# A change to a kernel

A Trainium2 kernel in Tile. Each change is traced through the code before it is run; then its result is given, and at the end why.

## The inputs

From the reference program:

~~~python
D_MODEL = 1024
BATCH = 1
SEQ = 1024
DEPTH = 1
SSM_HEADDIM = 64
SSM_HEADS = 16
SSM_INNER = SSM_HEADS * SSM_HEADDIM
SSM_GROUPS = 2
SSM_HPG = SSM_HEADS // SSM_GROUPS
SSM_STATE = 64
CONV_K = 4
CHUNK = 128
CONV_DIM = SSM_INNER + 2 * SSM_GROUPS * SSM_STATE
ATT_HEADS = 8
ATT_HEADDIM = 128
ATT_INNER = ATT_HEADS * ATT_HEADDIM
Q_BLOCK = 128
N_BRANCHES = 2
EPS = 1e-6
IN_SPLITS = (SSM_INNER, CONV_DIM, SSM_HEADS, ATT_INNER, ATT_INNER, ATT_INNER, ATT_INNER, ATT_HEADS, N_BRANCHES * D_MODEL)
IN_COLS = int(sum(IN_SPLITS))
kernel_name = "hybrid_ssd_fox_gated_block"
_drawn_inputs = setup_inputs
def setup_inputs(seed: int = 0) -> dict:
    key = jax.random.key(seed)
    ks = jax.random.split(key, 20)
    d = D_MODEL
    x = jax.random.normal(ks[0], (BATCH, SEQ, d), jnp.float32)
    c = jax.random.normal(ks[1], (BATCH, d), jnp.float32)
    w_ada = jax.random.normal(ks[2], (d, 3 * d), jnp.float32) * d ** -0.5 * 0.5
    b_ada = jax.random.normal(ks[3], (3 * d,), jnp.float32) * 0.01
    norm_w = 1.0 + 0.05 * jax.random.normal(ks[4], (d,), jnp.float32)
    w_in = jax.random.normal(ks[5], (d, IN_COLS), jnp.float32) * d ** -0.5
    conv_w = jax.random.normal(ks[6], (CONV_K, CONV_DIM), jnp.float32) * 0.5
    conv_b = jax.random.normal(ks[7], (CONV_DIM,), jnp.float32) * 0.02
    dt0 = jnp.exp(jax.random.uniform(ks[8], (SSM_HEADS,), jnp.float32, np.log(1e-3), np.log(1e-1)))
    dt_bias = dt0 + jnp.log(-jnp.expm1(-dt0))
    a_log = jnp.log(jax.random.uniform(ks[9], (SSM_HEADS,), jnp.float32, 1.0, 16.0))
    d_skip = 1.0 + 0.1 * jax.random.normal(ks[10], (SSM_HEADS,), jnp.float32)
    ssm_norm_w = 1.0 + 0.05 * jax.random.normal(ks[11], (SSM_INNER,), jnp.float32)
    b_f = jnp.linspace(1.0, 6.0, ATT_HEADS, dtype=jnp.float32) + 0.1 * jax.random.normal(ks[12], (ATT_HEADS,), jnp.float32)
    b_gate = jax.random.normal(ks[13], (N_BRANCHES * d,), jnp.float32) * 0.01
    w_proj_ssm = jax.random.normal(ks[14], (SSM_INNER, d), jnp.float32) * SSM_INNER ** -0.5
    w_proj_att = jax.random.normal(ks[15], (ATT_INNER, d), jnp.float32) * ATT_INNER ** -0.5
    w_out = jax.random.normal(ks[16], (d, d), jnp.float32) * d ** -0.5
    final_norm_w = 1.0 + 0.05 * jax.random.normal(ks[17], (d,), jnp.float32)
    return {"x": x, "c": c, "w_ada": w_ada, "b_ada": b_ada, "norm_w": norm_w, "w_in": w_in,
            "conv_w": conv_w, "conv_b": conv_b, "dt_bias": dt_bias, "a_log": a_log, "d_skip": d_skip,
            "ssm_norm_w": ssm_norm_w, "b_f": b_f, "b_gate": b_gate, "w_proj_ssm": w_proj_ssm,
            "w_proj_att": w_proj_att, "w_out": w_out, "final_norm_w": final_norm_w}
def setup_inputs(seed=0):
    import zlib
    import numpy as np
    out = dict(_drawn_inputs(seed))
    spreads = {}
    factors = {'b_ada': 8.0,
     'norm_w': 4.486,
     'conv_b': 28.644,
     'd_skip': 200.0,
     'ssm_norm_w': 19.803,
     'b_gate': 32.01}
    for name, (base, spread) in spreads.items():
        noise = np.random.default_rng([zlib.crc32(name.encode()), seed]).standard_normal(out[name].shape)
        drawn = base * np.exp(spread * noise) if base else spread * noise
        out[name] = __import__('jax').numpy.asarray(drawn.astype(out[name].dtype))
    for name, factor in factors.items():
        out[name] = (out[name] * factor).astype(out[name].dtype)
    return out
~~~

## The kernel

This version passes the check below. Parts that the changes do not touch are left out, as marked.

~~~python
from contextlib import ExitStack
import numpy as np
import concourse.bass as bass
import concourse.tile as tile
from concourse import mybir
from concourse.masks import make_identity
F32 = mybir.dt.float32
F32R = mybir.dt.float32r
AF = mybir.ActivationFunctionType
ALU = mybir.AluOpType
PSUM = bass.MemoryType.PSUM
DRAM = bass.MemoryType.DRAM
P = 128
S = 1024
D = 1024
NK = 8
NC = 8
SH = 16
AH = 8
EPS = 1e-6
QSCALE = 128 ** -0.5
BIG = 3.0e38
WU = 560
Z0, XB0, Q0, K0, ZA0, G0 = 0, 8, 18, 26, 34, 42
FIRST = (G0, G0 + 1, G0 + 2)
SPILL = (("q", 0), ("k", 0), ("k", 2), ("k", 4), ("q", 7), ("k", 7))
SB = (3, 4, 3)
HCLOSE = 6
FILL = [[0], [1, 2], [3, 4, 5], [6, 7, 8]]
PAIRS = [(G0 + 4, G0 + 5), (XB0 + 8, XB0 + 9), (G0 + 6, G0 + 7), (XB0, XB0 + 1), (Z0, Z0 + 1), (XB0 + 2, XB0 + 3),
         (Z0 + 2, Z0 + 3), (XB0 + 4, XB0 + 5), (G0 + 8, G0 + 9), (XB0 + 6, XB0 + 7), (G0 + 10, G0 + 11)]
PAIRS += [(Z0 + j, Z0 + j + 1) for j in (4, 6)] + [(ZA0 + j, ZA0 + j + 1) for j in (0, 2, 4, 6)]
PAIRS += [(G0 + 12, G0 + 13), (G0 + 14, G0 + 15)]
R_C, R_SHIFT, R_SCALE, R_NW, R_SNW, R_BG, R_CB, R_CW = 0, 8, 16, 24, 32, 40, 56, 66
NROWS = 106
def build(ctx, tc, t):
    nc = tc.nc
    V, A, G, PE, SP = nc.vector, nc.scalar, nc.gpsimd, nc.tensor, nc.sync
    const = ctx.enter_context(tc.tile_pool(name="const", bufs=1))
    wp = ctx.enter_context(tc.tile_pool(name="wp", bufs=1))
    evp = ctx.enter_context(tc.tile_pool(name="evp", bufs=1))
    dram = ctx.enter_context(tc.tile_pool(name="dram", bufs=1, space=DRAM))
    mmp = ctx.enter_context(tc.tile_pool(name="mmp", bufs=3, space=PSUM))
    def f32(ap):
        return ap.bitcast(F32)
    def ev(name):
        return evp.tile([P, 1028], F32, tag="ev", bufs=4, name=name)
    def unit(src, n):
        raw = raw_tile()
        SP.dma_start(out=raw[:, :n], in_=src)
        return split(raw, hi_tile(), lo_tile(), n)
    def raw_tile():
        return wp.tile([P, WU], F32, tag="wr", bufs=4, name="wr")
    def hi_tile():
        return wp.tile([P, WU], F32R, tag="wh", bufs=5, name="wh")
    def lo_tile():
        return wp.tile([P, WU], F32R, tag="wl", bufs=5, name="wl")
    def split(raw, hi, lo, n, eng=G):
        A.copy(out=hi[:, :n], in_=raw[:, :n])
        eng.tensor_tensor(out=lo[:, :n], in0=raw[:, :n], in1=f32(hi[:, :n]), op=ALU.subtract)
        return hi, lo
    def mm_tile():
        return mmp.tile([P, 512], F32, tag="mm", name="mm")
    def c_half(hf, units, xh, xl, ps):
        hs = slice(hf * 512, (hf + 1) * 512)
        for k in range(8):
            hi, lo = units[k // 4]
            cs = slice((k % 4) * P, (k % 4 + 1) * P)
            PE.matmul(ps, lhsT=hi[:, cs], rhs=xh[k][:, hs], start=(k == 0), stop=False)
            PE.matmul(ps, lhsT=hi[:, cs], rhs=xl[k][:, hs], start=False, stop=False)
            PE.matmul(ps, lhsT=lo[:, cs], rhs=xh[k][:, hs], start=False, stop=(k == 7))
    def c_slab(src, slab, xh, xl, evac):
        units = [unit(src[slab, u], 512) for u in range(2)]
        for hf in range(2):
            ps = mm_tile()
            c_half(hf, units, xh, xl, ps)
            evac(slice(hf * 512, (hf + 1) * 512), ps)
    def t_slab(srcs, n, xh, xl, evac, per=None):
        us = [unit(s, 2 * n) for s in srcs]
        per = per or 512 // n
        st = 512 // per
        for tb0 in range(0, 8, per):
            ps = mm_tile()
            for i in range(per):
                ts = slice((tb0 + i) * P, (tb0 + i + 1) * P)
                o = ps[:, i * st:i * st + n]
                for k in range(8):
                    hi, lo = us[k // 2]
                    cs = slice((k % 2) * n, (k % 2 + 1) * n)
                    PE.matmul(o, lhsT=xh[k][:, ts], rhs=hi[:, cs], start=(k == 0), stop=False)
                    PE.matmul(o, lhsT=xh[k][:, ts], rhs=lo[:, cs], start=False, stop=False)
                    PE.matmul(o, lhsT=xl[k][:, ts], rhs=hi[:, cs], start=False, stop=(k == 7))
            evac(tb0, ps.rearrange("p (i c) -> p i c", i=per))
    ident = const.tile([P, P], F32, name="ident")
    make_identity(nc, ident)
    ones = const.tile([P, P], F32, name="ones")
    V.memset(ones, 1.0)
    tri = const.tile([P, P], F32, name="tri")
    G.affine_select(out=tri, in_=ones, pattern=[[1, P]], channel_multiplier=-1, base=0,
                    compare_op=ALU.is_ge, fill=0.0)
    mhalf = const.tile([P, 8], F32, name="mhalf")
    V.memset(mhalf, -0.5)
    cols = const.tile([P, NROWS], F32, name="cols")
    hb = const.tile([P, 40], F32, name="hb")
    dskip = const.tile([P, 8], F32, name="dskip")
    f_scr = dram.tile([64, P], F32, name="f_scr")
    a_scr = dram.tile([P, P], F32, name="a_scr")
    e_scr = dram.tile([P, P], F32, name="e_scr")
    r_scr = dram.tile([8, P], F32, name="r_scr")
    o_scr = [dram.tile([P, S], F32, name=f"o_scr{h}") for h in range(AH)]
    g_scr = [dram.tile([P, S], F32, name=f"g_scr{j}") for j in range(16)]
    z_scr = [dram.tile([P, S], F32, name=f"z_scr{j}") for j in range(8)]
    za_scr = [dram.tile([P, S], F32, name=f"za_scr{j}") for j in range(8)]
    x_scr = [dram.tile([P, S], F32, name=f"x_scr{j}") for j in range(10)]
    u_scr = [dram.tile([P, S], F32, name=f"u_scr{j}") for j in range(8)]
    qk_scr = {(n, h): dram.tile([P, S], F32, name=f"{n}_scr{h}") for n, h in SPILL}
    v_scr = [[dram.tile([P, 4, 256], F32, name=f"v_scr{j}_{g}") for g in range(2)] for j in range(4)]
    hctx = ExitStack()
    hpool = hctx.enter_context(tc.tile_pool(name="hpool", bufs=1))
    hh = [hpool.tile([P, S], F32R, name=f"hh{k}") for k in range(NK)]
    hl = [hpool.tile([P, S], F32R, name=f"hl{k}") for k in range(NK)]
    def gate_out(j):
        gt = ev("gt")
        def evac(hs, ps):
            A.activation(out=gt[:, hs], in_=ps, func=AF.Tanh, scale=0.5, bias=cols[:, R_BG + j:R_BG + j + 1])
        return evac, lambda: SP.dma_start(out=g_scr[j], in_=gt[:, :S])
    with tc.tile_pool(name="st", bufs=1, side="right") as st, \
            tc.tile_pool(name="stp", bufs=1, space=PSUM) as stp:
        vrow = st.tile([NROWS, P], F32, name="vrow")
        SP.dma_start(out=vrow, in_=t["vecs"])
        xts, was, uraw = {}, {}, {}
        def load_x(*tbs):
            for tb in tbs:
                xts[tb] = st.tile([P, D], F32, tag="xt", bufs=8, name="xt")
                SP.dma_start(out=xts[tb], in_=t["x"][tb * P:(tb + 1) * P, :])
        def load_ada(g):
            was[g] = st.tile([P, 8, 256], F32, tag="wa", bufs=5, name="wa")
            was["last"] = SP.dma_start(out=was[g], in_=t["w_ada"][g])
        def load_unit(slab, u):
            uraw[slab, u] = raw_tile()
            SP.dma_start(out=uraw[slab, u][:, :512], in_=t["w_c"][slab, u])
# ... lines 142 to 152 left out
        for g in range(4, 8):
            load_ada(g)
        SP.dma_start(out=hb, in_=t["heads"].broadcast_to([P, 40]))
        dsb = st.tile([P, 16], F32, name="dsb")
        SP.dma_start(out=dsb, in_=t["d_skip"].broadcast_to([P, 16]))
        vps = stp.tile([P, 512], F32, tag="tp", bufs=1, name="tp")
        PE.transpose(out=vps[:, :NROWS], in_=vrow, identity=ident[:NROWS, :NROWS])
        V.tensor_copy(out=cols, in_=vps[:, :NROWS])
        V.tensor_scalar(out=cols[:, R_CB:NROWS], in0=cols[:, R_CB:NROWS], scalar1=0.5, scalar2=None, op0=ALU.mult)
        V.tensor_scalar(out=cols[:, R_BG:R_BG + 16], in0=cols[:, R_BG:R_BG + 16], scalar1=0.5, scalar2=None,
                        op0=ALU.mult)
        V.tensor_scalar(out=cols[:, R_SCALE:R_SCALE + 8], in0=cols[:, R_SCALE:R_SCALE + 8], scalar1=1.0, scalar2=None,
                        op0=ALU.add)
        tc_ = st.tile([P, 8], F32, name="tc_")
        A.activation(out=tc_, in_=cols[:, 0:8], func=AF.Tanh, scale=0.5)
        V.scalar_tensor_tensor(out=tc_, in0=tc_, scalar=1.0, in1=cols[:, 0:8], op0=ALU.add, op1=ALU.mult)
        V.tensor_scalar(out=cols[:, 0:8], in0=tc_, scalar1=0.5, scalar2=None, op0=ALU.mult)
        dv = dsb.rearrange("p (j two) -> p j two", two=2)
        V.tensor_copy(out=dskip[0:64], in_=dv[0:64, :, 0])
        V.tensor_copy(out=dskip[64:128], in_=dv[64:128, :, 1])
        ss = st.tile([P, 8], F32, name="ss")
        for tb in range(8):
# ... lines 175 to 177 left out
            rs = st.tile([P, 1], F32, tag="rs", bufs=8, name="rs")
# ... lines 179 to 181 left out
        av = st.tile([P, 8], F32, name="av")
        sv = st.tile([P, 8], F32, name="sv")
        ups = {}
        for i, (slab, hf) in enumerate([(slab, hf) for hf in range(2) for slab in FIRST]):
            ups[slab, hf] = mm_tile() if i < 3 else stp.tile([P, 512], F32, tag="um", bufs=3, name="um")
        uhl = {}
        for u in range(2):
            for slab in FIRST:
                if slab == FIRST[2]:
                    e = evp.tile([P, 1028], F32R, tag="ev", bufs=4, name="e2")
# ... lines 192 to 195 left out
        def ada_cols(k):
            cp = stp.tile([P, 512], F32, tag="cp", bufs=1, name="cp")
            acc = st.tile([P, 256], F32, tag="acc", bufs=2, name="acc")
# ... lines 199 to 211 left out
        def h_half(k, hf):
            fs = slice(hf * 512, (hf + 1) * 512)
            tp = stp.tile([P, 512], F32, tag="tp", bufs=1, name="tp")
            for i in range(4):
                PE.transpose(out=tp[:, i * P:(i + 1) * P], in_=xts[4 * hf + i][:, k * P:(k + 1) * P],
                             identity=ident)
            xa = st.tile([P, 512], F32, tag="xa", bufs=4, name="xa")
            A.activation(out=xa, in_=tp, func=AF.Identity, scale=av[:, k:k + 1], bias=sv[:, k:k + 1])
            A.copy(out=hh[k][:, fs], in_=xa)
            V.tensor_tensor(out=hl[k][:, fs], in0=xa, in1=f32(hh[k][:, fs]), op=ALU.subtract)
# ... lines 222 to 239 left out
    dt = const.tile([P, NC, SH], F32, name="dt")
    acs = const.tile([P, NC, SH], F32, name="acs")
    dec = const.tile([P, NC, SH], F32, name="dec")
    ed = const.tile([P, NC, 8], F32, name="ed")
    def gate_slab(j):
        evac, store = gate_out(j)
        c_slab(t["w_c"], G0 + j, hh, hl, evac)
        store()
    def v_slab(pair, dtf=None):
        vt = []
        def evac(tb, ps):
            per = ps.shape[1]
            g, i = tb // 4, tb % 4
            if i == 0:
                vt.append(ev("vt")[:, :1024].rearrange("p (i c) -> p i c", i=4))
            A.copy(out=vt[g][:, i:i + per, :], in_=ps[:, :, 0:256])
            if dtf is not None:
                V.tensor_copy(out=dtf[:, tb:tb + per, :], in_=ps[:, :, 256:280])
            if i + per == 4:
                SP.dma_start(out=v_scr[pair][g], in_=vt[g])
# ... lines 260 to 264 left out
    with tc.tile_pool(name="pa", bufs=1, side="right") as pa, \
            tc.tile_pool(name="pap", bufs=1, space=PSUM) as pap:
        def dt_chain(dtf, tmp):
            def sl(i):
                return tmp[:, i * 192:(i + 1) * 192].rearrange("p (c n) -> p c n", n=24)
# ... lines 270 to 292 left out
            ps = pap.tile([P, 512], F32, tag="pp", bufs=5, name="pp")
# ... lines 294 to 299 left out
        def ssm_sums():
# ... lines 301 to 306 left out
            ps = pap.tile([P, 512], F32, tag="pp", bufs=5, name="pp")
# ... lines 308 to 327 left out
        def pe_tile():
            return pa.tile([P, 512], F32, tag="pe", bufs=4, name="pe")
        def t_forms(k):
            th1, tl1, th2, tl2 = (pa.tile([P, S], F32R, name=f"t{n}{k}") for n in ("ha", "la", "hb", "lb"))
# ... lines 332 to 345 left out
        def bank():
            banks.append(0)
            if len(banks) % 8 in (1, 2, 3):
                return mm_tile()
            return pap.tile([P, 512], F32, tag="pp", bufs=5, name="pp")
        def c_pair(sa, sb, evac_a, evac_b):
            def raw_in(slab, u):
                r = raw_tile()
                SP.dma_start(out=r[:, :512], in_=t["w_c"][slab, u])
                return r
            def s_tile(tag, dtype, bufs):
                return pa.tile([P, 512], dtype, tag=tag, bufs=bufs, name=tag)
            def a_form(raw):
                return split(raw, hi_tile(), lo_tile(), 512)
            def s_form(raw):
                return split(raw, s_tile("sh", F32R, SB[1]), s_tile("sl", F32R, SB[2]), 512)
# ... lines 362 to 374 left out
            f3 = s_form(s4)
            def prod(f, xs, k0, hf):
                ps = bank()
                hs = slice(hf * 512, (hf + 1) * 512)
                for k in range(4):
                    w = slice(k * P, (k + 1) * P)
                    xh, xl = xs[k0 + k]
                    PE.matmul(ps, lhsT=f[0][:, w], rhs=xh[:, hs], start=(k == 0), stop=False)
                    PE.matmul(ps, lhsT=f[0][:, w], rhs=xl[:, hs], start=False, stop=False)
                    PE.matmul(ps, lhsT=f[1][:, w], rhs=xh[:, hs], start=False, stop=(k == 3))
                return ps
# ... lines 386 to 404 left out
        def silu_out(scr):
            zt = ev("zt")
            def evac(hs, ps):
                A.activation(out=zt[:, hs], in_=ps, func=AF.Tanh, scale=0.5)
                V.scalar_tensor_tensor(out=zt[:, hs], in0=zt[:, hs], scalar=1.0, in1=ps, op0=ALU.add, op1=ALU.mult)
            return evac, lambda: SP.dma_start(out=scr, in_=zt[:, :S])
        def conv_out(j):
            xp = ev("xp")
            V.memset(xp[:, 0:3], 0.0)
            def evac(hs, ps):
                A.copy(out=xp[:, 3 + hs.start:3 + hs.stop], in_=ps)
            def store():
                v = ev("cv")[:, :S]
                V.tensor_scalar(out=v, in0=xp[:, 0:S], scalar1=cols[:, R_CW + j:R_CW + j + 1],
                                scalar2=cols[:, R_CB + j:R_CB + j + 1], op0=ALU.mult, op1=ALU.add)
                for i in range(1, 4):
                    V.scalar_tensor_tensor(out=v, in0=xp[:, i:i + S], scalar=cols[:, R_CW + 10 * i + j:R_CW + 10 * i + j + 1],
                                           in1=v, op0=ALU.mult, op1=ALU.add)
                A.activation(out=xp[:, :S], in_=v, func=AF.Tanh)
                V.scalar_tensor_tensor(out=v, in0=xp[:, :S], scalar=1.0, in1=v, op0=ALU.add, op1=ALU.mult)
                SP.dma_start(out=x_scr[j], in_=v)
            return evac, store
        def slab_out(s):
            if s < XB0:
                return silu_out(z_scr[s])
            if s < Q0:
                return conv_out(s - XB0)
            if s < G0:
                return silu_out(za_scr[s - ZA0])
            return gate_out(s - G0)
        tmp = ev("tmp")
        dtf = tmp[:, 0:192].rearrange("p (c n) -> p c n", n=24)
        v_slab(0, dtf)
# ... lines 438 to 447 left out
    with tc.tile_pool(name="sd", bufs=1, side="right") as sd, \
            tc.tile_pool(name="sdp", bufs=1, space=PSUM) as sdp:
        def sp():
            return sdp.tile([P, 512], F32, tag="sp", bufs=4, name="sp")
        def x_in(j, name):
            x = sd.tile([P, S], F32, tag="xs", bufs=4, name=name)
            SP.dma_start(out=x, in_=x_scr[j])
            return x
        ch = sd.tile([P, S], F32R, name="ch")
        cl = sd.tile([P, S], F32R, name="cl")
        bh, bl = (sd.tile([P, S], F32R, tag="m4", bufs=3, name="m4") for _ in range(2))
        for j, hi, lo in ((8, bh, bl), (9, ch, cl)):
            split(x_in(j, "bc"), hi, lo, S, V)
        cb = [sd.tile([P, NC, P], F32, name=f"cb{g}") for g in range(2)]
        bt = sd.tile([P, NC - 1, 2, P], F32R, name="bt")
        for c in range(NC):
            tk = slice(c * P, (c + 1) * P)
            for g in range(2):
                gs = slice(g * 64, (g + 1) * 64)
                cps = sp()
                for i, (x, y) in enumerate(((bh, ch), (bh, cl), (bl, ch))):
                    PE.matmul(cps[:, 0:P], lhsT=x[gs, tk], rhs=y[gs, tk], start=(i == 0), stop=(i == 2))
                V.tensor_tensor(out=cb[g][:, c, :], in0=cps[:, 0:P], in1=tri, op=ALU.mult)
            if c < NC - 1:
                bps = sp()
                PE.transpose(out=bps[:, 0:P], in_=f32(bh[:, tk]), identity=ident)
                PE.transpose(out=bps[:, P:2 * P], in_=f32(bl[:, tk]), identity=ident)
                A.copy(out=bt[:, c], in_=bps[:, 0:256].rearrange("p (i c) -> p i c", i=2))
        def ssd_quad(qd, xs):
            g = qd // 2
            gs = slice(g * 64, (g + 1) * 64)
            st32 = sd.tile([P, 256], F32, tag="st32", bufs=1, name="st32")
            sn = None
            for c in range(NC):
                tk = slice(c * P, (c + 1) * P)
                r0 = c * 16 + 4 * qd
                m4 = sd.tile([P, 2, 4, P], F32R, tag="m4", bufs=3, name="m4")
                ab = sd.tile([P, 4, P], F32, tag="ab", bufs=3, name="ab")
                SP.dma_start(out=ab, in_=a_scr[r0:r0 + 4].rearrange("(o h) l -> o h l", o=1).broadcast_to([P, 4, P]))
                for i in range(4):
                    A.activation(out=ab[:, i, :], in_=ab[:, i, :], func=AF.Relu, scale=-1.0,
                                 bias=acs[:, c, 4 * qd + i:4 * qd + i + 1])
                A.activation(out=ab, in_=ab, func=AF.Exp, scale=-1.0)
                V.tensor_tensor(out=ab, in0=ab, in1=cb[g][:, c:c + 1, :].broadcast_to([P, 4, P]), op=ALU.mult)
                split(ab, m4[:, 0], m4[:, 1], 4)
                xps = sdp.tile([P, 512], F32, tag="xp", bufs=1, name="xp")
                for i in range(2):
                    PE.transpose(out=xps[:, i * P:(i + 1) * P], in_=xs[i][:, tk], identity=ident)
                xr = sd.tile([P, 4, 256], F32R, tag="xr", bufs=2, name="xr")
                def h4(ap):
                    return ap.rearrange("p (h d) -> p h d", h=4)
                def hb4(src):
                    return src[:, c, 4 * qd:4 * qd + 4].rearrange("p (h o) -> p h o", o=1).broadcast_to([P, 4, 64])
                xd = sd.tile([P, 256], F32, tag="xd", bufs=2, name="xd")
                V.tensor_tensor(out=h4(xd), in0=h4(xps[:, 0:256]), in1=hb4(dt), op=ALU.mult)
                if c < NC - 1:
                    xe = sd.tile([P, 256], F32, tag="xe", bufs=2, name="xe")
                    G.tensor_tensor(out=h4(xe), in0=h4(xd), in1=hb4(dec), op=ALU.mult)
                    split(xe, xr[:, 2], xr[:, 3], 256)
                split(xd, xr[:, 0], xr[:, 1], 256, V)
                so = sn
                if c < NC - 1:
                    sps = sp()
                    for n, (x, y) in enumerate(((0, 2), (1, 2), (0, 3))):
                        PE.matmul(sps[:, 0:256], lhsT=bt[:, c, x, :], rhs=xr[:, y, :], start=(n == 0), stop=(n == 2))
                    if c == 0:
                        V.tensor_copy(out=st32[gs], in_=sps[gs, 0:256])
                    else:
                        for i in range(4):
                            hq = slice(i * 64, (i + 1) * 64)
                            V.scalar_tensor_tensor(out=st32[gs, hq], in0=st32[gs, hq],
                                                   scalar=ed[gs, c, 4 * (qd % 2) + i:4 * (qd % 2) + i + 1],
                                                   in1=sps[gs, hq], op0=ALU.mult, op1=ALU.add)
                    sn = sd.tile([P, 2, 256], F32R, tag="sn", bufs=2, name="sn")
                    split(st32[gs], sn[gs, 0], sn[gs, 1], 256)
                yd = sp()
                for i in range(4):
                    o = yd[0:64, (i % 2) * 256 + (i // 2) * P:(i % 2) * 256 + (i // 2) * P + P]
                    xsl = slice(i * 64, (i + 1) * 64)
                    for n, (x, y) in enumerate(((0, 0), (1, 0), (0, 1))):
                        PE.matmul(o, lhsT=xr[:, x, xsl], rhs=m4[:, y, i, :], start=(n == 0), stop=(n == 2))
                yt = sd.tile([P, 256], F32, tag="yt", bufs=2, name="yt")
                if c > 0:
                    eb = sd.tile([P, 2, P], F32, tag="eb", bufs=2, name="eb")
                    for z in range(2):
                        SP.dma_start(out=eb[z * 64:(z + 1) * 64],
                                     in_=e_scr[r0:r0 + 4].rearrange("(r two) l -> two r l", two=2)[z:z + 1]
                                     .broadcast_to([64, 2, P]))
                    yo = sp()
                    for i in range(2):
                        ps_ = slice(i * P, (i + 1) * P)
                        for n, (x, y) in enumerate(((0, ch), (1, ch), (0, cl))):
                            PE.matmul(yo[:, ps_], lhsT=so[gs, x, ps_], rhs=y[gs, tk], start=(n == 0), stop=(n == 2))
                    V.tensor_tensor(out=yt, in0=yo[:, 0:256], in1=eb.rearrange("p r l -> p (r l)"), op=ALU.mult)
                    V.tensor_tensor(out=yt[0:64], in0=yd[0:64, 0:256], in1=yt[0:64], op=ALU.add)
                    V.tensor_tensor(out=yt[64:128], in0=yd[0:64, 256:512], in1=yt[64:128], op=ALU.add)
                else:
                    V.tensor_copy(out=yt[0:64], in_=yd[0:64, 0:256])
                    V.tensor_copy(out=yt[64:128], in_=yd[0:64, 256:512])
                for i in range(2):
                    x = xs[i][:, tk]
                    V.scalar_tensor_tensor(out=x, in0=x, scalar=dskip[:, 2 * qd + i:2 * qd + i + 1],
                                           in1=yt[:, i * P:(i + 1) * P], op0=ALU.mult, op1=ALU.add)
        def qk_spill(n, h):
            qt = ev("qt")
            def evac(hs, ps):
                A.activation(out=qt[:, hs], in_=ps, func=AF.Copy, scale=-QSCALE if n == "q" else 1.0)
            c_slab(t["w_c"], (Q0 if n == "q" else K0) + h, hh, hl, evac)
            SP.dma_start(out=qk_scr[n, h], in_=qt[:, :S])
        fill = [lambda p=p: v_slab(p) for p in (1, 2, 3)] + [lambda a=a: qk_spill(*a) for a in SPILL]
        sacc = sd.tile([P, S], F32, name="sacc")
        for qd in range(4):
            xs = [x_in(j, "xs") for j in (2 * qd, 2 * qd + 1)]
            ssd_quad(qd, xs)
            for i, x in enumerate(xs):
                j = 2 * qd + i
                zt = sd.tile([P, S], F32, tag="zt", bufs=2, name="zt")
                SP.dma_start(out=zt, in_=z_scr[j])
                for hs in (slice(0, 512), slice(512, 1024)):
                    V.tensor_tensor(out=x[:, hs], in0=x[:, hs], in1=zt[:, hs], op=ALU.mult)
                    if j == 0:
                        A.activation(out=sacc[:, hs], in_=x[:, hs], func=AF.Square)
                    else:
                        A.activation(out=zt[:, hs], in_=x[:, hs], func=AF.Square)
                        G.tensor_tensor(out=sacc[:, hs], in0=sacc[:, hs], in1=zt[:, hs], op=ALU.add)
                SP.dma_start(out=u_scr[j], in_=x)
            for f in FILL[qd]:
                fill[f]()
        rps = sp()
        for tb in range(8):
            PE.matmul(rps[:, 2 * tb:2 * tb + 1], lhsT=sacc[:, tb * P:(tb + 1) * P], rhs=ones[:, 0:1],
                      start=True, stop=True)
        rc = const.tile([P, 8], F32, name="rc")
        V.tensor_scalar(out=rc, in0=rps[:, 0:16].rearrange("p (a two) -> p a two", two=2)[:, :, 0],
                        scalar1=1.0 / 1024, scalar2=4 * EPS, op0=ALU.mult, op1=ALU.add)
        G.tensor_tensor(out=rc, in0=rc, in1=mhalf, op=ALU.pow)
        rtp = sp()
        PE.transpose(out=rtp[0:8, 0:P], in_=rc, identity=ident)
        rr = const.tile([8, P], F32, name="rr")
        V.tensor_copy(out=rr, in_=rtp[0:8, 0:P])
        SP.dma_start(out=r_scr, in_=rr)
    rctx, finx = ExitStack(), ExitStack()
    m0p = rctx.enter_context(tc.tile_pool(name="m0p", bufs=1, side="right"))
    uh, ul, m1 = [], [], []
    def u_load():
        fp = finx.enter_context(tc.tile_pool(name="fin", bufs=1))
        def finl(name, dtype=F32):
            return fp.tile([P, S], dtype, tag="finl", bufs=16, name=name)
        rb = ev("rb")[:, :S]
        SP.dma_start(out=rb, in_=r_scr.rearrange("(o c) l -> o (c l)", o=1).broadcast_to([P, S]))
        for j in range(8):
            uh.append(finl("uh", F32R))
            ul.append(finl("ul", F32R))
            nw = cols[:, R_SNW + j:R_SNW + j + 1]
            ut = ev("ut")
            SP.dma_start(out=ut[:, :S], in_=u_scr[j])
            for hs in (slice(0, 512), slice(512, 1024)):
                (G if j % 2 else V).tensor_tensor(out=ut[:, hs], in0=ut[:, hs], in1=rb[:, hs], op=ALU.mult)
                A.activation(out=uh[j][:, hs], in_=ut[:, hs], func=AF.Copy, scale=nw)
                V.scalar_tensor_tensor(out=ul[j][:, hs], in0=ut[:, hs], scalar=nw, in1=f32(uh[j][:, hs]),
                                       op0=ALU.mult, op1=ALU.subtract)
        return finl
    def ssm_proj(j, m):
        gt = ev("gt")
        SP.dma_start(out=gt[:, :S], in_=g_scr[j])
        def evac(hs, ps):
            V.scalar_tensor_tensor(out=m[:, hs], in0=gt[:, hs], scalar=1.0, in1=ps, op0=ALU.add, op1=ALU.mult)
        c_slab(t["w_ps"], j, uh, ul, evac)
        m1.append(m)
    with tc.tile_pool(name="at", bufs=1, side="right") as at, \
            tc.tile_pool(name="atp", bufs=1, space=PSUM) as atp:
        def qk_slab(h):
            qh, ql, kh, kl = (at.tile([P, S], F32R, tag=n, bufs=2, name=n) for n in ("qh", "ql", "kh", "kl"))
            def q_evac(hs, ps):
                A.activation(out=qh[:, hs], in_=ps, func=AF.Copy, scale=-QSCALE)
                V.scalar_tensor_tensor(out=ql[:, hs], in0=ps, scalar=-QSCALE, in1=f32(qh[:, hs]),
                                       op0=ALU.mult, op1=ALU.subtract)
            def k_evac(hs, ps):
                A.copy(out=kh[:, hs], in_=ps)
                V.tensor_tensor(out=kl[:, hs], in0=ps, in1=f32(kh[:, hs]), op=ALU.subtract)
            for n, slab, evac, hi, lo in (("q", Q0 + h, q_evac, qh, ql), ("k", K0 + h, k_evac, kh, kl)):
                if (n, h) in SPILL:
                    qt = ev("qt")
                    SP.dma_start(out=qt[:, :S], in_=qk_scr[n, h])
                    split(qt, hi, lo, S)
                else:
                    c_slab(t["w_c"], slab, hh, hl, evac)
            return qh, ql, kh, kl
        def z_load(h):
            zg = ev("zg")
            SP.dma_start(out=zg[:, :S], in_=za_scr[h])
            return zg
        def v_load(pair):
            vh, vl = [], []
            for g in range(2):
                vt = ev("vt")[:, :1024].rearrange("p (i c) -> p i c", i=4)
                SP.dma_start(out=vt, in_=v_scr[pair][g])
                vh.append(at.tile([P, 4, 256], F32R, tag="vh", bufs=3, name="vh"))
                vl.append(at.tile([P, 4, 256], F32R, tag="vl", bufs=3, name="vl"))
                split(vt, vh[g], vl[g], 4)
            return vh, vl
        def attend(h, q, vhl, zg):
            qh, ql, kh, kl = q
            vh, vl = vhl
            vs = slice((h % 2) * P, (h % 2 + 1) * P)
            fb = at.tile([P, S], F32, tag="fb", bufs=2, name="fb")
            SP.dma_start(out=fb, in_=f_scr[8 * h:8 * h + 8].rearrange("(o c) l -> o (c l)", o=1).broadcast_to([P, S]))
            for qq in (3, 2, 1, 0):
                prs = {}
                for b in (2 * qq + 1, 2 * qq):
                    n = (b + 1) * P
                    bs = slice(b * P, n)
                    G.affine_select(out=fb[:, bs], in_=fb[:, bs], pattern=[[-1, P]], channel_multiplier=1, base=0,
                                    compare_op=ALU.is_ge, fill=BIG)
                    pr = at.tile([P, S], F32, tag="pr", bufs=4, name="pr")
                    sm = at.tile([P, 2], F32, tag="sm", bufs=4, name="sm")
                    for n0 in range(0, n, 512):
                        n1 = min(n, n0 + 512)
                        lg = atp.tile([P, 512], F32, tag="lg", bufs=2, name="lg")
                        for i, (x, y) in enumerate(((qh, kh), (qh, kl), (ql, kh))):
                            PE.matmul(lg[:, :n1 - n0], lhsT=x[:, bs], rhs=y[:, n0:n1], start=(i == 0), stop=(i == 2))
                        V.tensor_tensor_reduce(out=pr[:, n0:n1], in0=lg[:, :n1 - n0], in1=fb[:, n0:n1], op0=ALU.add,
                                               op1=ALU.min, scale=1.0, scalar=BIG,
                                               accum_out=sm[:, n0 // 512:n0 // 512 + 1])
                    if n > 512:
                        V.tensor_tensor(out=sm[:, 0:1], in0=sm[:, 0:1], in1=sm[:, 1:2], op=ALU.min)
                    A.activation(out=pr[:, :n], in_=pr[:, :n], func=AF.Exp, scale=-1.0, bias=sm[:, 0:1],
                                 accum_out=sm[:, 1:2])
                    V.reciprocal(out=sm[:, 1:2], in_=sm[:, 1:2])
                    G.tensor_scalar(out=pr[:, :n], in0=pr[:, :n], scalar1=sm[:, 1:2], scalar2=0.5,
                                    op0=ALU.mult, op1=ALU.mult)
                    prs[b] = pr
                pv = atp.tile([P, 512], F32, tag="pv", bufs=1, name="pv")
                for jp in range(qq + 1):
                    last = jp == qq
                    w = 384 if last else 512
                    tp = atp.tile([P, 512], F32, tag="tp", bufs=2, name="tp")
                    blocks = [(2 * jp, 2 * qq, 0), (2 * jp, 2 * qq + 1, 128)]
                    blocks += [(2 * jp + 1, 2 * qq + 1, 256)] if last else [(2 * jp + 1, 2 * qq, 256),
                                                                           (2 * jp + 1, 2 * qq + 1, 384)]
                    for kb, b, o in blocks:
                        PE.transpose(out=tp[:, o:o + P], in_=prs[b][:, kb * P:(kb + 1) * P], identity=ident)
                    pth = at.tile([P, 512], F32R, tag="pth", bufs=2, name="pth")
                    ptl = at.tile([P, 512], F32R, tag="ptl", bufs=2, name="ptl")
                    A.copy(out=pth[:, :w], in_=tp[:, :w])
                    V.tensor_tensor(out=ptl[:, :w], in0=tp[:, :w], in1=f32(pth[:, :w]), op=ALU.subtract)
                    for kb in (2 * jp, 2 * jp + 1):
                        d = (kb % 2) * 256
                        o0 = 128 if (last and kb % 2) else 0
                        m = 256 - o0
                        for i, (x, y) in enumerate(((vh, pth), (vl, pth), (vh, ptl))):
                            PE.matmul(pv[:, o0:256], lhsT=x[kb // 4][:, kb % 4, vs], rhs=y[:, d:d + m],
                                      start=(kb == 0 and i == 0), stop=(kb == 2 * qq + 1 and i == 2))
                o = zg[:, qq * 256:(qq + 1) * 256]
                V.tensor_tensor(out=o, in0=pv[:, :256], in1=o, op=ALU.mult)
            SP.dma_start(out=o_scr[h], in_=zg[:, :S])
        qkt = qk_slab(0)
        vv = v_load(0)
        for h in range(AH):
            if h == HCLOSE:
                hctx.close()
                finl = u_load()
            zg = z_load(h)
            attend(h, qkt, vv, zg)
            if h < AH - 1:
                if h % 2:
                    vv = v_load((h + 1) // 2)
                qkt = qk_slab(h + 1)
        ssm_proj(0, m0p.tile([P, S], F32, name="m0"))
    x4p = rctx.enter_context(tc.tile_pool(name="x4p", bufs=1, side="right"))
    frp = rctx.enter_context(tc.tile_pool(name="frp", bufs=1, side="right"))
    def x4(name, dtype=F32):
        return x4p.tile([P, S], dtype, tag="x4", bufs=7, name=name)
    def finr(name, dtype=F32):
        return frp.tile([P, S], dtype, tag="finr", bufs=15, name=name)
    with tc.tile_pool(name="finp", bufs=1, space=PSUM) as fpp:
        oh, ol = [], []
        def o_load(h):
            of = ev("of")
            SP.dma_start(out=of[:, :S], in_=o_scr[h])
            new = finr if h < 7 else finl
            oh.append(new("oh", F32R))
            ol.append(new("ol", F32R))
            split(of[:, :S], oh[h], ol[h], S, V if h == 7 else G)
        for j in range(1, 8):
            ssm_proj(j, x4(f"m{j}"))
            o_load(j - 1)
        o_load(7)
        gacc = ev("gacc")
        for g in range(4):
            gc = slice(g * 256, (g + 1) * 256)
            for hf in range(2):
                wa = ev("wga")[:, :1024].rearrange("p (k c) -> p k c", k=4)
                SP.dma_start(out=wa, in_=t["w_gate"][g, hf])
                for kk in range(4):
                    k = hf * 4 + kk
                    if k == 0:
                        V.tensor_scalar(out=gacc[:, gc], in0=wa[:, kk, :], scalar1=cols[:, k:k + 1], scalar2=None,
                                        op0=ALU.mult)
                    else:
                        V.scalar_tensor_tensor(out=gacc[:, gc], in0=wa[:, kk, :], scalar=cols[:, k:k + 1],
                                               in1=gacc[:, gc], op0=ALU.mult, op1=ALU.add)
        gb = finr("gb")
        gbias = ev("gbias")
        SP.dma_start(out=gbias[:, :D], in_=t["b_gate_ada"].broadcast_to([P, D]))
        for hf in range(2):
            hs = slice(hf * 512, (hf + 1) * 512)
            gps = fpp.tile([P, 512], F32, tag="gps", bufs=1, name="gps")
            PE.matmul(gps, lhsT=ones, rhs=gacc[:, hs], start=True, stop=True)
            V.tensor_tensor(out=gb[:, hs], in0=gps, in1=gbias[:, hs], op=ALU.add)
        V.tensor_scalar(out=gb, in0=gb, scalar1=0.5, scalar2=None, op0=ALU.mult)
        fw = finl("fw")
        SP.dma_start(out=fw, in_=t["final_norm_w"].broadcast_to([P, D]))
        mh_, ml_ = [], []
        for j in range(8):
            gt = ev("gt")
            SP.dma_start(out=gt[:, :S], in_=g_scr[8 + j])
            new = x4 if j in (4, 5) else finl
            hi, lo = new("mgh", F32R), new("mgl", F32R)
            def evac(hs, ps):
                V.scalar_tensor_tensor(out=gt[:, hs], in0=gt[:, hs], scalar=1.0, in1=ps, op0=ALU.add, op1=ALU.mult)
                (G if j < 6 else V).tensor_tensor(out=gt[:, hs], in0=gt[:, hs], in1=m1[j][:, hs], op=ALU.add)
                split(gt[:, hs], hi[:, hs], lo[:, hs], 512, V)
            c_slab(t["w_pa"], j, oh, ol, evac)
            mh_.append(hi)
            ml_.append(lo)
        rt = []
        for tb in range(8):
            r = (finr if tb else finl)("rt")
            SP.dma_start(out=r, in_=t["x"][tb * P:(tb + 1) * P, :])
            rt.append(r)
        qq = const.tile([P, 8, 2], F32, name="qq")
        for sl4 in range(4):
            ccs = slice(sl4 * 256, (sl4 + 1) * 256)
            def evac(tb0, ps):
                for i in range(ps.shape[1]):
                    tb = tb0 + i
                    r = rt[tb]
                    tm = ev("tm")
                    V.tensor_tensor(out=tm[:, 0:256], in0=ps[:, i, 0:256], in1=gb[:, ccs], op=ALU.mult)
                    V.tensor_tensor(out=r[:, ccs], in0=r[:, ccs], in1=tm[:, 0:256], op=ALU.add)
                    if sl4 == 2:
                        A.activation(out=tm[:, 256:1024], in_=r[:, 0:768], func=AF.Square, accum_out=qq[:, tb, 0:1])
                        V.tensor_scalar(out=qq[:, tb, 0:1], in0=qq[:, tb, 0:1], scalar1=1.0 / D, scalar2=EPS,
                                        op0=ALU.mult, op1=ALU.add)
                        G.tensor_tensor(out=r[:, 0:768], in0=r[:, 0:768], in1=fw[:, 0:768], op=ALU.mult)
                    if sl4 == 3:
                        A.activation(out=tm[:, 0:256], in_=r[:, ccs], func=AF.Square, accum_out=qq[:, tb, 1:2])
                        V.tensor_scalar(out=qq[:, tb, 1:2], in0=qq[:, tb, 1:2], scalar1=1.0 / D,
                                        scalar2=qq[:, tb, 0:1], op0=ALU.mult, op1=ALU.add)
                        G.tensor_tensor(out=qq[:, tb, 1:2], in0=qq[:, tb, 1:2], in1=mhalf[:, 0:1], op=ALU.pow)
                        V.tensor_tensor(out=r[:, ccs], in0=r[:, ccs], in1=fw[:, ccs], op=ALU.mult)
                        A.activation(out=r[:, 0:512], in_=r[:, 0:512], func=AF.Copy, scale=qq[:, tb, 1:2])
                        V.tensor_scalar(out=r[:, 512:1024], in0=r[:, 512:1024], scalar1=qq[:, tb, 1:2], scalar2=None,
                                        op0=ALU.mult)
# ... lines 803 to 806 left out
def _c_units(w):
    n = w.shape[1] // 128
    return np.ascontiguousarray(w.reshape(2, 4, 128, n, 128).transpose(3, 0, 2, 1, 4)).reshape(n, 2, 128, 512)
def _ada_blocks(w):
    return np.ascontiguousarray(w.reshape(8, 128, 2, 8, 128).transpose(3, 1, 0, 2, 4)).reshape(8, 128, 8, 256)
def _ada_groups(w):
    m = w.shape[1]
    return np.ascontiguousarray(w.reshape(2, 4, 128, m, 4, 256).transpose(4, 0, 2, 1, 3, 5)).reshape(4, 2, 128, 4, 256 * m)
def _t_units(w, c):
    n = w.shape[1] // c
    return np.ascontiguousarray(w.reshape(4, 2, 128, n, c).transpose(3, 0, 2, 1, 4)).reshape(n, 4, 128, 2 * c)
def kernel(**inputs):
# ... lines 819 to 845 left out
    t = {k: nc.dram_tensor(k, a.shape, mybir.dt.from_np(a.dtype), kind="ExternalInput").ap() for k, a in arrays.items()}
    t["out"] = nc.dram_tensor("out", (S, D), F32, kind="ExternalOutput").ap()
# ... lines 848 to 852 left out
~~~

## The check

Each version is built for the chip and then run in the instruction-level simulator with its race detector on. The run must end, and the outputs must be finite and agree with the reference within bounds. A version can fail by a data race, a semaphore race, a deadlock, NaN or inf, wrong values, a read of memory that it has not written, or a refusal by the build. The simulator fills memory that was never written with NaN and refuses most reads of bytes that still belong to an earlier tile. Tile gives a tile its slot at its first write; tiles of one tag take their slots in the order in which the code first writes them, while other ready work may be reordered; a deadlock over slots is found when the kernel is built. The race detector takes semaphore waits and drains, with what follows from them, as order. Queue order serves between TensorE's matmuls and transposes, except in the row-tile case below; on another engine it does not order a compute instruction's write after an earlier compute instruction's read, whatever the distance. It also counts as data races, when nothing orders them, two engines on one PSUM bank and 32-partition quadrant, reads included; two matmuls from different row tiles of one tiling mode into one bank and quadrant; and two Pool instructions in which different Q7 cores both read or both write the same 16 partitions, the cores being counted from each operand's start partition. A wait on an engine's compute instruction covers its earlier compute instructions. Most reads of SBUF or PSUM bytes last written under another tensor's name are refused, padding included.

## Change 1, to the kernel above

~~~diff
--- before.py
+++ after.py
@@ -23,9 +23,10 @@
 WU = 560
 Z0, XB0, Q0, K0, ZA0, G0 = 0, 8, 18, 26, 34, 42
 FIRST = (G0, G0 + 1, G0 + 2)
-SPILL = (("q", 0), ("k", 0), ("k", 2), ("k", 4), ("q", 7), ("k", 7))
+SPILL = (("q", 0), ("k", 0), ("k", 1), ("k", 3), ("k", 5),("q", 7), ("k", 7))
 SB = (3, 4, 3)
-HCLOSE = 6
+HCLOSE = 7
+NF = 2
 FILL = [[0], [1, 2], [3, 4, 5], [6, 7, 8]]
 PAIRS = [(G0 + 4, G0 + 5), (XB0 + 8, XB0 + 9), (G0 + 6, G0 + 7), (XB0, XB0 + 1), (Z0, Z0 + 1), (XB0 + 2, XB0 + 3),
          (Z0 + 2, Z0 + 3), (XB0 + 4, XB0 + 5), (G0 + 8, G0 + 9), (XB0 + 6, XB0 + 7), (G0 + 10, G0 + 11)]
@@ -109,6 +110,7 @@
     r_scr = dram.tile([8, P], F32, name="r_scr")
     o_scr = [dram.tile([P, S], F32, name=f"o_scr{h}") for h in range(AH)]
     g_scr = [dram.tile([P, S], F32, name=f"g_scr{j}") for j in range(16)]
+    m_scr = {j: dram.tile([P, S], F32, name=f"m_scr{j}") for j in range(1, NF)}
     z_scr = [dram.tile([P, S], F32, name=f"z_scr{j}") for j in range(8)]
     za_scr = [dram.tile([P, S], F32, name=f"za_scr{j}") for j in range(8)]
     x_scr = [dram.tile([P, S], F32, name=f"x_scr{j}") for j in range(10)]
@@ -593,8 +595,6 @@
         fp = finx.enter_context(tc.tile_pool(name="fin", bufs=1))
         def finl(name, dtype=F32):
             return fp.tile([P, S], dtype, tag="finl", bufs=16, name=name)
-        rb = ev("rb")[:, :S]
-        SP.dma_start(out=rb, in_=r_scr.rearrange("(o c) l -> o (c l)", o=1).broadcast_to([P, S]))
         for j in range(8):
             uh.append(finl("uh", F32R))
             ul.append(finl("ul", F32R))
@@ -602,7 +602,6 @@
             ut = ev("ut")
             SP.dma_start(out=ut[:, :S], in_=u_scr[j])
             for hs in (slice(0, 512), slice(512, 1024)):
-                (G if j % 2 else V).tensor_tensor(out=ut[:, hs], in0=ut[:, hs], in1=rb[:, hs], op=ALU.mult)
                 A.activation(out=uh[j][:, hs], in_=ut[:, hs], func=AF.Copy, scale=nw)
                 V.scalar_tensor_tensor(out=ul[j][:, hs], in0=ut[:, hs], scalar=nw, in1=f32(uh[j][:, hs]),
                                        op0=ALU.mult, op1=ALU.subtract)
@@ -714,6 +713,10 @@
                     vv = v_load((h + 1) // 2)
                 qkt = qk_slab(h + 1)
         ssm_proj(0, m0p.tile([P, S], F32, name="m0"))
+        for j in range(1, NF):
+            m = ev("m")
+            ssm_proj(j, m)
+            SP.dma_start(out=m_scr[j], in_=m[:, :S])
     x4p = rctx.enter_context(tc.tile_pool(name="x4p", bufs=1, side="right"))
     frp = rctx.enter_context(tc.tile_pool(name="frp", bufs=1, side="right"))
     def x4(name, dtype=F32):
@@ -729,8 +732,17 @@
             oh.append(new("oh", F32R))
             ol.append(new("ol", F32R))
             split(of[:, :S], oh[h], ol[h], S, V if h == 7 else G)
+        gb = finr("gb")
+        SP.dma_start(out=gb, in_=r_scr.rearrange("(o c) l -> o (c l)", o=1).broadcast_to([P, S]))
         for j in range(1, 8):
-            ssm_proj(j, x4(f"m{j}"))
+            if j < NF:
+                m1[j] = x4(f"m{j}")
+                SP.dma_start(out=m1[j], in_=m_scr[j])
+            else:
+                ssm_proj(j, x4(f"m{j}"))
+            G.tensor_tensor(out=m1[j], in0=m1[j], in1=gb, op=ALU.mult)
+            if j == 1:
+                G.tensor_tensor(out=m1[0], in0=m1[0], in1=gb, op=ALU.mult)
             o_load(j - 1)
         o_load(7)
         gacc = ev("gacc")
@@ -747,7 +759,6 @@
                     else:
                         V.scalar_tensor_tensor(out=gacc[:, gc], in0=wa[:, kk, :], scalar=cols[:, k:k + 1],
                                                in1=gacc[:, gc], op0=ALU.mult, op1=ALU.add)
-        gb = finr("gb")
         gbias = ev("gbias")
         SP.dma_start(out=gbias[:, :D], in_=t["b_gate_ada"].broadcast_to([P, D]))
         for hf in range(2):
~~~

### Trace

1. The diff, hunk by hunk.
 - Constants: `SPILL` goes from 6 to 7 entries (k1, k3, k5 replace k2, k4), `HCLOSE` goes from 6 to 7, and `NF = 2` is new. `FILL` is a context line.
 - `m_scr`: one DRAM tile, key 1, [128, 1024].
 - `u_load`: the `rb` tile (tag "ev"), its DMA from `r_scr` and the multiply of `ut` are removed.
 - End of the `at` block: `m = ev("m")`, `ssm_proj(1, m)`, and a store to `m_scr[1]`.
 - Final block: `gb` (tag "finr") is loaded from `r_scr`, `m1[1]` is reloaded from DRAM, and Pool multiplies `m1[j]` and `m1[0]` by `gb`. The later `gb = finr("gb")` is removed.

2. Who uses `SPILL`? There are three users: the `qk_scr` dict (one DRAM tile per entry), the `fill` list, and `if (n, h) in SPILL` in `qk_slab`. The fill list is `[v_slab(p) for p in (1, 2, 3)] + [qk_spill(*a) for a in SPILL]`. It now has 3 + 7 = 10 entries:
 - 0, 1, 2 are v_slab 1, 2, 3
 - 3 is q0, 4 is k0, 5 is k1
 - 6 is k3, 7 is k5, 8 is q7
 - 9 is k7

3. Does every entry run? The only printed calls are `for f in FILL[qd]: fill[f]()`.
 - qd = 0 calls 0.
 - qd = 1 calls 1 and 2.
 - qd = 2 calls 3, 4, 5.
 - qd = 3 calls 6, 7, 8.
 Before the change there were 9 entries, and indices 0 to 8 covered all of them. Now index 9, `qk_spill("k", 7)`, has no caller in the printed lines. Nothing else printed writes `qk_scr[n, h]`, since its sole writer is the `SP.dma_start(out=qk_scr[n, h], in_=qt[:, :S])` inside `qk_spill`, which is defined locally in the `sd` block.

4. Is `qk_scr["k", 7]` read? In the `at` loop, h = 6 passes `if h < AH - 1` (6 < 7) and calls `qk_slab(7)`. For ("q", 7) the entry is in `SPILL`, and index 8 wrote it. For ("k", 7) the entry is also in `SPILL`, so `SP.dma_start(out=qt[:, :S], in_=qk_scr[n, h])` reads the DRAM tile and `split(qt, hi, lo, S)` feeds `kh` and `kl` for head 7. The `else` branch that would compute k7 with `c_slab` is not taken. So all 128 x 1024 floats of the source were never written. `dram` is a pool with bufs=1, and, if a DRAM tile takes a slot, the tile has no first write to give it a slot. Could another tile's write stand in? A write to another name would still not be a write of this tile. The read is therefore of unwritten memory on every schedule.

5. Are the other heads served? At h = 0, q0 and k0 are spilled by 3 and 4. At head 1, q1 is computed and k1 comes from index 5. At head 2 both are computed. At head 3, k3 comes from 6, and at head 5, k5 comes from 7. Heads 4 and 6 are computed from `hh`/`hl`. Only k7 has no producer.

6. Does `HCLOSE = 7` free `hh` too early? `qk_slab(6)` runs at the end of h = 5 and `qk_slab(7)` at the end of h = 6. `hctx.close()` comes at the start of h = 7, before `attend(7)`, which reads only `at` tiles. The `fin` pool then takes 16 tiles of 4 KiB, 64 KiB, where `hpool` held 16 tiles of 4 KiB. The sizes are equal and this closes.

7. Is taking r out of `u_load` sound? `rb` varies over the token axis, which is the column of `uh`. The projection contracts over channels, so `ps` is linear per column, and `(g + 1) * ps * r` equals the old product. The factor `nw` stays in the split. The sum in `sacc` comes from the earlier `x`, so `r_scr` is unchanged. `m1[0]` is multiplied once, at j = 1, and `m1[1]` to `m1[7]` once each. The values agree apart from rounding.

8. List and tags. `ssm_proj(0)` and `ssm_proj(1, m)` append, giving length 2, so `m1[1] = x4("m1")` is a legal replacement. j = 2 appends at index 2, and so on to index 7. The x4 tiles are m1 to m7, seven for bufs=7, as before. `m_scr[1]` is written by the store of `m[:, :S]` after both `evac` halves fill columns 0 to 1023, and columns 1024 to 1027 are not read. Within `ssm_proj(1, m)`, `gt` is first written before `m`, and each is released after its last reader, so four "ev" slots suffice.

9. Does `gb` moved earlier overfill "finr"? `gb` takes one slot and `o_load(0..6)` take 14, so 15 of 15, the same set as before. `o_load(7)` uses `finl`. The later `V.tensor_tensor(out=gb[:, hs], in0=gps, ...)` overwrites the r values after the Pool reads. This is the same tile, and Tile tracks write after read with semaphores. The final read in `evac` then sees the gate. `out=m1[j]` in place on Pool has operands all in SBUF, so PSUM is not involved; the Trainium skill's PSUM page bars only PSUM operands there. All operands start at partition 0, so each Q7 core reads and writes its own 16 partitions.

10. Weighing. The reordering of r, the DRAM round trip of `m1[1]` and the tag counts all close. What remains is certain: index 9 of `fill` is never called while `qk_slab(7)` loads `qk_scr["k", 7]`. Were such a read let through, NaN would follow in head 7's logits, but the unwritten read itself comes first. The forecast is a failure by a read of memory that was never written.

Verdict before the run: it reads memory that it has not written, or goes out of bounds (chance of passing: 2 in 100).

### Result

The version produced NaN or inf.

~~~text
NonfiniteError: k_scr7_152 has 131072 nan elements, 100%
~~~

## Trying a fix

Steps 3 and 4 found it: `NonfiniteError` names `k_scr7_152`, the tile `qk_scr["k", 7]`, and its 131072 NaN elements are 128 x 1024, all of it. The repair must call fill index 9; `FILL` is the place that keeps the seven-entry `SPILL`.

~~~diff
--- before.py
+++ after.py
@@ -28,5 +28,5 @@
 HCLOSE = 7
 NF = 2
-FILL = [[0], [1, 2], [3, 4, 5], [6, 7, 8]]
+FILL = [[0], [1, 2], [3, 4, 5], [6, 7, 8, 9]]
 PAIRS = [(G0 + 4, G0 + 5), (XB0 + 8, XB0 + 9), (G0 + 6, G0 + 7), (XB0, XB0 + 1), (Z0, Z0 + 1), (XB0 + 2, XB0 + 3),
          (Z0 + 2, Z0 + 3), (XB0 + 4, XB0 + 5), (G0 + 8, G0 + 9), (XB0 + 6, XB0 + 7), (G0 + 10, G0 + 11)]
~~~

All ten entries now run before the `at` block, while `hh` and `hl` are live, so `k7` is stored before `qk_slab(7)` loads it. The added work takes one more `ev` tile in turn. `gb` now holds one of 15 `finr` slots early, leaving 14 that free up for seven `rt` tiles. A slot deadlock or a hidden fault around the moved scaling is possible, but the counts close, so a pass is likely. Chance of passing: 90 in 100.

The patched version passed the check.

The run confirms that index 9 in `FILL` cures the fault: `k7` is now stored before it is loaded. It was not run on a chip. Nothing of the change is given up, and no hunk was tested alone. The first try's "The repair must call fill index 9" is too strong: without `("k", 7)` in `SPILL`, `qk_slab(7)` would call `c_slab` before `hctx.close()`, at the cost of part of the change.

## Why change 1 failed

The deciding rule is from the code: every member of `SPILL` must be run by `FILL`, since membership alone redirects the read. Before the change the nine entries matched the nine indices, and that match was all that protected the load. The NaN fill is the check's rule. A chip would be harmed too: by the code, head 7 would take its keys from whatever those DRAM bytes held (not run).

The trace in hindsight. The forecast of a failure and its cause was right, but the class it named was not the one reported. Step 3 decided it by counting entries against indices, and step 4 followed the reader. Step 10 expected the unwritten read to precede NaN; the check reported NaN instead. Step 4's doubt over "no first write to give it a slot" is settled: the version got as far as that report.

Step 6 is false in "reads only `at` tiles": `attend` also reads `ident`, `zg` and `f_scr`. None is `hh` or `hl`, so its conclusion stands. Step 8 is incomplete in "The x4 tiles are m1 to m7": the last block also takes four "x4" tiles for `mgh` and `mgl` at j = 4 and 5. They take over slots of `m1[1]` to `m1[4]` once those have been read, as before the change, so its conclusion stands.

The patched version keeps `HCLOSE = 7`, the late multiply by `gb`, the round trip of `m1[1]` and the early `gb` slot. Its pass supports the conclusions of steps 6 to 9 together.

To carry over. When a tuple both redirects reads to a scratch tile and lengthens a work list that a separate index table walks, count the list against the table after any change of the tuple's length.
